# A change to a kernel

A Trainium2 kernel in raw Bass. Each change is traced through the code before it is run; then its result is given, and at the end why.

## The inputs

From the reference program:

~~~python
D_MODEL = 1024
BATCH = 1
SEQ = 2048
DEPTH = 1
DEC_BATCH = 8
DEC_SEQ = 4
PAST_LEN = 16384
PAGE_SIZE = 128
M_HEADS = 4
M_QK_DIM = 64
M_V_DIM = 128
M_WIDTH = M_HEADS * M_V_DIM
M_CHUNK = 128
FORGET_BIAS = 3.0
A_HEADS = 8
A_KV_HEADS = 2
A_GROUP = A_HEADS // A_KV_HEADS
A_HEAD_DIM = 64
A_WIDTH = A_HEADS * A_HEAD_DIM
WINDOW = 128
ROPE_THETA = 10000.0
D_FF = 2816
CONV_W = 3
EPS = 1e-6
SPLIT_SIZES = (M_HEADS * M_QK_DIM, M_HEADS * M_QK_DIM, M_WIDTH, M_WIDTH, M_HEADS, M_HEADS,
               A_WIDTH, A_KV_HEADS * A_HEAD_DIM, A_KV_HEADS * A_HEAD_DIM, 2 * D_MODEL)
D_IN_PROJ = sum(SPLIT_SIZES)
kernel_name = "hybrid_mlstm_swa_convffn_step"
F32 = jnp.float32
_drawn_inputs = setup_inputs
def setup_inputs(seed: int = 0) -> dict:
    key = jax.random.key(seed)
    ks = jax.random.split(key, 24)
    nrm = jax.random.normal
    D = D_MODEL
    return {
        "x_prompt": nrm(ks[0], (BATCH, SEQ, D), F32),
        "x_sample": nrm(ks[1], (DEC_BATCH, DEC_SEQ, D), F32),
        "state_mlstm_C": 0.5 * nrm(ks[2], (DEPTH, DEC_BATCH, M_HEADS, M_QK_DIM, M_V_DIM), F32),
        "state_mlstm_n": 0.5 * nrm(ks[3], (DEPTH, DEC_BATCH, M_HEADS, M_QK_DIM), F32),
        "state_mlstm_m": nrm(ks[4], (DEPTH, DEC_BATCH, M_HEADS), F32),
        "cache_swa_k": nrm(ks[5], (DEPTH, DEC_BATCH, WINDOW, A_KV_HEADS, A_HEAD_DIM), F32),
        "cache_swa_v": nrm(ks[6], (DEPTH, DEC_BATCH, WINDOW, A_KV_HEADS, A_HEAD_DIM), F32),
        "state_ffn_conv": nrm(ks[7], (DEPTH, DEC_BATCH, CONV_W - 1, 2 * D_FF), F32),
        "g_mix": 1.0 + 0.05 * nrm(ks[8], (DEPTH, D), F32),
        "w_in": nrm(ks[9], (DEPTH, D, D_IN_PROJ), F32) * D ** -0.5,
        "b_igate": 0.1 * nrm(ks[10], (DEPTH, M_HEADS), F32),
        "b_fgate": FORGET_BIAS + 0.5 * nrm(ks[11], (DEPTH, M_HEADS), F32),
        "g_mhead": 1.0 + 0.05 * nrm(ks[12], (DEPTH, M_HEADS, M_V_DIM), F32),
        "a_sinks": 0.5 * nrm(ks[13], (DEPTH, A_KV_HEADS, A_GROUP), F32),
        "w_a": nrm(ks[14], (DEPTH, M_WIDTH, D), F32) * M_WIDTH ** -0.5,
        "w_b": nrm(ks[15], (DEPTH, A_WIDTH, D), F32) * A_WIDTH ** -0.5,
        "w_out": nrm(ks[16], (DEPTH, D, D), F32) * D ** -0.5,
        "g_ffn": 1.0 + 0.05 * nrm(ks[17], (DEPTH, D), F32),
        "w_up": nrm(ks[18], (DEPTH, D, 2 * D_FF), F32) * D ** -0.5,
        "w_conv": nrm(ks[19], (DEPTH, CONV_W, 2 * D_FF), F32) * CONV_W ** -0.5,
        "b_conv": 0.02 * nrm(ks[20], (DEPTH, 2 * D_FF), F32),
        "w_down": nrm(ks[21], (DEPTH, D_FF, D), F32) * D_FF ** -0.5,
        "g_final": 1.0 + 0.05 * nrm(ks[22], (D,), F32),
    }
def setup_inputs(seed=0):
    import zlib
    import numpy as np
    out = dict(_drawn_inputs(seed))
    spreads = {}
    factors = {'g_mhead': 3.567, 'a_sinks': 122.508, 'b_conv': 3.761}
    for name, (base, spread) in spreads.items():
        noise = np.random.default_rng([zlib.crc32(name.encode()), seed]).standard_normal(out[name].shape)
        drawn = base * np.exp(spread * noise) if base else spread * noise
        out[name] = __import__('jax').numpy.asarray(drawn.astype(out[name].dtype))
    for name, factor in factors.items():
        out[name] = (out[name] * factor).astype(out[name].dtype)
    return out
~~~

## The kernel

This version passes the check below. Parts that the changes do not touch are left out, as marked.

~~~python
import math
from contextlib import ExitStack
import concourse.bass as bass
from concourse import mybir
F32 = mybir.dt.float32
F32R = mybir.dt.float32r
ALU = mybir.AluOpType
ACT = mybir.ActivationFunctionType
AX = mybir.AxisListType
P = 128
D = 1024
KT = D // P
SEQ = 2048
CHUNKS = SEQ // P
SEQS, STEPS = 8, 4
SAMP = SEQS * STEPS
# ... lines 17 to 22 left out
FT = FF // P
# ... lines 24 to 28 left out
def constants():
# ... lines 30 to 53 left out
    at, n = {}, 0
    for k, v in parts.items():
        at[k] = (n, n + v.shape[1])
        n += v.shape[1]
    return at, np.concatenate([np.asarray(v, np.float32) for v in parts.values()], 1)
# ... lines 59 to 65 left out
PIECES = [(c, s0 + c - c0, 264 if c == 1536 else 256) for c0, s0, w in ROWS for c in range(c0, c0 + w - 8, 256)]
WRAWS = 3
def project_phase(nc, a, scratch, ctx, ev, sb, pb, next_ev):
    def wait(engine, name, count):
        if not (isinstance(count, int) and count <= 0):
            engine.wait_ge(ev(name), count)
# ... lines 72 to 74 left out
    low, high = scratch["low"], scratch["high"]
    k8 = lambda t: t.rearrange("p (k c) -> p k c", k=KT)
    ident, ones = high[:, 8720:8848], high[:, 8848:8976]
# ... lines 78 to 112 left out
    def _(sp):
# ... lines 114 to 118 left out
        def weights(j):
            if j >= NP:
                return
            _, c0, w = PIECES[j]
# ... lines 123 to 135 left out
        def weights_again(j):
            _, c0, w = PIECES[j]
# ... lines 138 to 146 left out
        def ahead():
# ... lines 148 to 151 left out
            for u in range(GRAWS):
                at = KT * TB + KT * P * u
# ... lines 154 to 193 left out
    def _(pe):
# ... lines 195 to 206 left out
        def sample_row(r):
# ... lines 208 to 210 left out
            _, w = samp_rows[r]
# ... lines 212 to 239 left out
    def _(act):
# ... lines 241 to 255 left out
        def w_high(j):
            if j >= NP:
                return
            c0, _, w = PIECES[j]
            wait(act, f"w_in{j % WRAWS}", 16 * (j // WRAWS + 1))
            act.activation(wh[:, :, c0:c0 + w], raw[j % WRAWS][:, :, 0:w], ACT.Copy).then_inc(ev("w_hi"), 1)
# ... lines 262 to 288 left out
    def _(dve):
# ... lines 290 to 319 left out
        def w_low(j):
            if j >= NP:
                return
            c0, _, w = PIECES[j]
# ... lines 324 to 357 left out
    def _(pool):
# ... lines 359 to 373 left out
SPANS = 5
TB = (SEQ + SAMP) // SPANS
MO = 4
SGN = MO + 2 * KT
GUNITS = SPANS * SGN
# ... lines 379 to 394 left out
def mixer_phase(nc, a, scratch, ctx, ev, sb, pb, next_ev):
    def wait(engine, name, count):
        if not (isinstance(count, int) and count <= 0):
            engine.wait_ge(ev(name), count)
# ... lines 399 to 402 left out
    low, high = scratch["low"], scratch["high"]
    at = [0]
# ... lines 405 to 411 left out
    K = lambda name, r=P: cst[0:r, CAT[name][0]:CAT[name][1]]
# ... lines 413 to 502 left out
    def _(sp):
# ... lines 504 to 654 left out
    def unit_high(act, u):
# ... lines 656 to 659 left out
        act.activation(wh[u % GWS][:], raw[u % GRAWS], ACT.Copy).then_inc(ev("gw_hi"), 1)
# ... lines 661 to 672 left out
    def units_act(act, n, k):
        for u, h in PLACES[n][k]:
            last = (u + 1) % SGN == 0 and u + 1 < GUNITS
# ... lines 676 to 717 left out
    def gates_dve(dve):
        dve.wait_ge(ev("gz_in"), 48)
        dve.tensor_tensor(gz[:], gz[:], bc(small_b[:, None, :], [P, N, 8]), ALU.add).then_inc(ev("gz_ready"), 1)
# ... lines 721 to 735 left out
    def gates_act(act):
# ... lines 737 to 739 left out
        act.activation(gn[:], gn[:], ACT.Ln, bias=1.0).then_inc(ev("gl_ready"), 1)
# ... lines 741 to 793 left out
    def run_pe_last(pe):
        pe.wait_ge(ev("cmx_ready"), 1)
        pe.matmul(p3[:, W4:2 * W4], K("last"), flat(cmx[:]), start=True, stop=True)
        pe.matmul(p3[:, 2 * W4:3 * W4], K("last"), flat(ball[:, 0:CHUNKS, :]), start=True, stop=True).then_inc(ev("lastv_done"), 1)
# ... lines 798 to 806 left out
    def run_dve_max(dve):
        dve.wait_ge(ev("run_ready"), 1)
        for i in range(7):
            src, dst, at = run[i % 2][0:W4], run[1 - i % 2][0:W4], P // 2
# ... lines 811 to 820 left out
    def run_dve_states(dve):
        dve.wait_ge(ev("lastv_ready"), 1)
        for c in range(CHUNKS):
# ... lines 824 to 826 left out
            dve.tensor_tensor(m0all[:, c + 1, :], mlall[:, c, :], lastv[:, 1, c, :], ALU.add).then_inc(ev("m0_step"), 1)
# ... lines 828 to 842 left out
    def run_act_all(act):
# ... lines 844 to 848 left out
        act.activation(decall[DK:P], exall[DK:P, 3, :, 1:4:2], ACT.Copy).then_inc(ev("decall_ready"), 1)
    def run_act_out(act):
        act.wait_ge(ev("nmt_tr"), 1)
        act.activation(run[0][0:W4, 0:P], p3[0:W4, 0:P], ACT.Copy).then_inc(ev("nmt_ready"), 1)
# ... lines 853 to 869 left out
    def mix_pe_last(pe, n, q, last="last"):
# ... lines 871 to 873 left out
        pe.matmul(P_LAST, K(last), bm[:], start=True, stop=True).then_inc(ev("last_done"), 1)
# ... lines 875 to 991 left out
    def mix_dve_last(dve, n, q):
# ... lines 993 to 1000 left out
        dve.tensor_tensor(m0[:], m0[:], P_LAST[:, 0:4], ALU.add).then_inc(ev("m_ready"), 1)
    def mix_dve_sm(dve, n, q, i):
# ... lines 1003 to 1005 left out
        dve.scalar_tensor_tensor(sm[i][:], p45[:].rearrange("p a (b c) -> p (a b) c", b=2), SCALE,
                                 bc(band[:, None, :], [P, AG, 256]), ALU.mult, ALU.add).then_inc(ev("sm_ready"), 1)
# ... lines 1008 to 1015 left out
    def mix_dve_pn(dve, n, q, i):
        wait(dve, "p_ready", 2 * n - 1 + i)
        dve.tensor_tensor(sden[i][:], ske[i][:], sum_[i][:], ALU.add).then_inc(ev("sden_ready"), 1)
# ... lines 1019 to 1051 left out
    def mix_dve_h2(dve, n, q):
        wait(dve, "hq_ready", n)
        dve.tensor_reduce(hv[:], hq[:], AX.X, ALU.add).then_inc(ev("hv1_ready"), 1)
        wait(dve, "hv1_ready", n)
        dve.tensor_scalar(hv[:], hv[:], 1.0 / DV, EPS, ALU.mult, ALU.add).then_inc(ev("hv2_ready"), 1)
# ... lines 1057 to 1067 left out
    def mix_act_tr(act, n, q):
        wait(act, "aq_tr", n)
        wait(act, "sc_done", 2 * n - 2)
        act.activation(aqs[:] if n == S else aqt[:], p45[:, 1, :].rearrange("p (a b) -> p a b", a=4), ACT.Copy).then_inc(ev("aqt_ready"), 1)
        wait(act, "k_tr", n)
        act.activation(kts[:] if n == S else ktr[:, q, :], P_KT, ACT.Copy).then_inc(ev("kt_ready"), 1)
        wait(act, "qk_tr", n)
        wait(act, "inter_done", n - 1)
        act.activation(qkt[:], p45[:, 0, :].rearrange("p (a b) -> p a b", a=4), ACT.Copy).then_inc(ev("qkt_ready"), 1)
# ... lines 1077 to 1109 left out
    def mix_act_pt(act, n, q, i):
        wait(act, "p_tr", 2 * n - 1 + i)
        wait(act, "pv_done", 2 * n - 2 + i)
        act.activation(pt[:], p45[:].rearrange("p a (b c) -> p (a b) c", b=4), ACT.Copy).then_inc(ev("pt_ready"), 1)
    def mix_act_st(act, n, q):
        wait(act, "s_tr", n)
        wait(act, "intra_done", n - 1)
        act.activation(st[:], p3[:].rearrange("p (a b) -> p a b", a=4), ACT.Copy).then_inc(ev("st_ready"), 1)
    def mix_act_hm(act, n, q):
        wait(act, "hm_tr", n)
        hh_stored(act, n - 2, q)
        act.activation(ht[q][:, 0:4, :], p3[:].rearrange("p (a b) -> p a b", a=4), ACT.Copy).then_inc(ev("hmt_ready"), 1)
# ... lines 1122 to 1126 left out
    def mix_pool_v(pool, n, q):
        rows_ready(pool, n)
        wait(pool, "pv_done", 2 * n - 2)
        pool.tensor_tensor(var[:, q], ar[q][:, 640:768].rearrange("p (h d) -> p h d", h=KVH), bc(K("ones")[:, 0:1, None], [P, KVH, HD]), ALU.mult).then_inc(ev("vr_ready"), 1)
# ... lines 1131 to 1153 left out
    def samp_act_kc(act):
        act.wait_ge(ev("kc_tr"), 1)
        act.activation(kct, p45[:].rearrange("p a (b c) -> p (a b) c", b=4), ACT.Copy).then_inc(ev("kct_ready"), 1)
# ... lines 1157 to 1200 left out
    def samp_dve_pn(dve):
        t = sm[0][:].rearrange("p a b -> p (a b)")[:, 0:2 * (P + SAMP)].rearrange("p (g c) -> p g c", g=KVH)
        wait(dve, "p_ready", 2 * S - 1)
        dve.tensor_tensor(sden[0][:, 0:KVH], ske[0][:, 0:KVH], sum_[0][:, 0:KVH], ALU.add).then_inc(ev("sden_ready"), 2)
# ... lines 1205 to 1215 left out
    def samp_act_pt(act):
        wait(act, "p_tr", 2 * S - 1)
        act.activation(ptn[0:SAMP, 256:512], p45[0:SAMP, 0, 256:512], ACT.Copy)
        act.activation(ptn[:, 0:256], p45[:, 0, 0:256], ACT.Copy).then_inc(ev("pt_ready"), 2)
# ... lines 1220 to 1298 left out
    def gated_dve(dve):
        _, gated, heads, _, ghd = ahead_of_ffn(scratch)
# ... lines 1301 to 1307 left out
    def _(pe):
# ... lines 1309 to 1364 left out
    def _(dve):
# ... lines 1366 to 1390 left out
        dve.tensor_reduce(sinkr[:], sinkj[:], AX.X, ALU.add).then_inc(ev("sinkr_ready"), 1)
# ... lines 1392 to 1454 left out
    def _(act):
# ... lines 1456 to 1505 left out
    def _(pool):
# ... lines 1507 to 1533 left out
SPANS = 5
TB = (SEQ + SAMP) // SPANS
MO = 4
SGN = MO + 2 * KT
RAWS = 3
PAIRS = 3
START = (0, 696, 1392, SEQ + SAMP)
WIDE = 348
END = PAIRS - 1
WIDTH = [(START[p + 1] - START[p]) // 2 for p in range(PAIRS)]
WEND = SEQ - START[END]
UW = 2 + WEND + SEQS * (2 + STEPS)
QUAD = 512
RING = 6
TILE = list(range(GT * GROUPS, FT)) + list(range(GT * GROUPS))
PARTS = (4, 4, 4, 4, 4, 2)
# ... lines 1550 to 1556 stand in the diff
FRESH, LAST_IN = (0, 1), (2, 3, 5, 6)
NQ = len(PRODUCTS)
XT_AT = {"b11": 0, "b21": 1, "b22": 2, "t1": 3, "t2": 4, "t3": 5, "t4": 6}
def halves(t0, t1):
    out = []
    for h in range(BLOCKS):
        lo, hi = max(t0, h * PT), min(t1, h * PT + PT, SEQ)
        if lo < hi:
            out.append((h, lo - h * PT, hi - h * PT, lo - t0))
# ... lines 1566 to 1568 left out
def span_halves(b):
    return halves(TB * b, TB * b + TB)
def pair_halves(p):
    return halves(START[p], START[p + 1])
def plan():
# ... lines 1574 to 1576 left out
    for p in range(PAIRS):
        at = 0
        for part in range(len(PARTS)):
# ... lines 1580 to 1582 left out
            at = stop
            units += [("down", p, KT * part + o) for o in range(KT)]
    return units
PLAN = plan()
AT = {u: v for v, u in enumerate(PLAN)}
C_UNITS = SPANS * 2 * KT
DONE, FIRST, CHUNK = [], [0], []
for _v, (_kind, _b, _i) in enumerate(PLAN):
# ... lines 1591 to 1595 left out
DOWN_AT = [v for v, u in enumerate(PLAN) if u[0] == "down"]
DOWN_N = {v: i for i, v in enumerate(DOWN_AT)}
def banks():
    bank, before, count, at = [], [], [0] * 8, 0
    for v, (kind, b, i) in enumerate(PLAN):
        mine = []
        if kind in ("branch", "out"):
# ... lines 1603 to 1609 left out
        before.append([count[m] for m in mine])
        for m in mine:
            count[m] += 1
        if kind != "down":
            closed = list(count)
    return bank, before, closed
BANK, BEFORE, CLOSED = banks()
def split_until(v):
    return min(FIRST[v + 1] + AHEAD_W - (1 if v < C_UNITS else 0), len(CHUNK))
def part_of(r):
    return next(p for p in range(len(PARTS)) if r < BEGIN[p + 1])
def behind(n):
    return AT["q", n, NQ - 1] + 1
def posts():
# ... lines 1624 to 1630 stand in the diff
            out.setdefault(v + k, []).extend((name, n) for name in names)
# ... lines 1632 to 1647 stand in the diff
    return ([high[:, KT * P * i:KT * P * i + KT * P] for i in range(RAWS)], tile(at, MO), tile(at + MO * TB, KT),
            [high[:, AHEAD_G + TB * j:AHEAD_G + TB * j + TB] for j in range(2)], scratch["ghd"][:])
AHEAD_G = 8264
HIGH = 9424
def ffn_phase(nc, a, scratch, ctx, ev, sb, pb, next_ev):
    def wait(engine, name, count):
        if not (isinstance(count, int) and count <= 0):
            engine.wait_ge(ev(name), count)
    hhs, sgs, xrs, xns, sums = scratch["mixed"], scratch["gates"], scratch["x_res"], scratch["x_norm"], scratch["sums"]
    raw, sgm, heads, gates0, ghd = ahead_of_ffn(scratch)
    low, high = scratch["low"], scratch["high"]
    eps, spare = sb("f_eps", [P, 1]), sb("f_spare", [P, 1])
# ... lines 1660 to 1666 left out
    with ExitStack() as early:
        es = lambda n, s, d=F32: early.enter_context(nc.sbuf_tensor(n, s, d))
        es("f_gap", [P, 2 * XT - KT * TB * 3 - 2 * TB * (KT - 1)])
        xspan = [k8(low[:, 0:KT * TB]), es("f_xspan", [P, KT, TB])]
# ... lines 1671 to 1682 left out
    xres = low[:, 0:KT * W2].rearrange("p (k t) -> p k t", k=KT)
    at = KT * W2
    ones, taps = low[:, at:at + P], low[:, at + P:at + P + 8 * FT].rearrange("p (f c) -> p f c", f=FT)
# ... lines 1686 to 1690 left out
    at = RAWS * KT * P + MO * TB
    u = [high[:, at + UW * s:at + UW * s + UW] for s in range(2)]
    stage = [high[:, at:at + 2 * W2], nrm[:, 0:2 * W2]]
    at += 2 * UW
    c = [high[:, at + W2 * s:at + W2 * s + W2] for s in range(2)]
    tsum = high[:, at:at + 4 * WIDE].rearrange("p (j t) -> p j t", j=4)
    at += 2 * W2
    a22 = [quad(at), quad(4 * QUAD)]
    slot["s1"], slot["s2"] = quad(AHEAD_G), quad(AHEAD_G + QUAD)
    assert at + QUAD <= AHEAD_G and AHEAD_G + 2 * QUAD <= HIGH
    fsq, facc = [nrm[:, WIDE * i:WIDE * i + WIDE] for i in range(2)], nrm[:, 2 * WIDE:4 * WIDE]
    def role(n, name):
        return a22[n % 2] if name == "a22" else slot[name]
    def role_event(n, name):
        if name == "a22":
# ... lines 1706 to 1712 stand in the diff
    def shifted(p, flat, t, j):
        w = WEND if p == END else 2 * WIDTH[p]
        out = [(flat[:, 0:w], t[:, j:j + w])]
        if p == END:
            out.append((flat[:, w:w + SAMP].rearrange("p (s j) -> p s j", s=SEQS), samp(t)[:, :, j:j + STEPS]))
# ... lines 1718 to 1720 left out
    def pieces(p, t, h):
        w = WIDTH[p]
        if p < END or h == 0:
# ... lines 1724 to 1731 left out
    def evacuated(engine, v, i):
        engine.wait_ge(ev(f"ps_read{BANK[v][i]}"), BEFORE[v][i] + 1)
    def chunk_ready(engine, e):
        v, k = CHUNK[e]
        kind, n, i = PLAN[v]
        if kind in ("branch", "out"):
            engine.wait_ge(ev(f"w_in{v % RAWS}"), 16 * (v // RAWS + 1))
        elif kind == "down":
            d = DOWN_N[v]
            engine.wait_ge(ev(f"d_in{d % 3}"), sum(16 * pieces_of(i) for i in range(d % 3, d + 1, 3)))
# ... lines 1742 to 1747 left out
    def down_pieces(d):
        _, p, i = PLAN[DOWN_AT[d]]
# ... lines 1750 to 1763 left out
        kind, n, i = PLAN[v]
        if kind in ("branch", "out"):
# ... lines 1766 to 1775 left out
    prep_low = {v + 1: x for v, x in prep_at.items()}
    post = posts()
    sums_at = {}
    for _n in range(FT):
        for _j, _which in ((1, (1, 3)), (2, (2,)), (6, (4,))):
            e = QC[_n][_j]
            v = next(v for v in range(len(PLAN)) if split_until(v) > e) - 1
            sums_at.setdefault(v, []).extend((_n, w) for w in _which)
    norm_at = {}
    for _b in range(SPANS):
        _v = AT["branch", _b + 1, 0] if _b + 1 < SPANS else AT["q", 0, 2]
        norm_at[_b] = _v
    span4_at = {AT["q", 0, 5]: (0, 1), AT["q", 0, 6]: (2, 3), AT["q", 1, 1]: (4, 5), AT["q", 1, 3]: (6, 7)}
    fin_sq, fin_y = {}, {}
    for _p in range(1, PAIRS):
        _n = FT * _p
        for x in range(2 * KT):
            fin_sq.setdefault(AT["q", _n + x // 2 // NQ, x // 2 % NQ], []).append((_p - 1, x))
        for k, (g, j) in enumerate(((2, 2), (2, 4), (2, 5), (3, 0), (3, 1), (3, 3), (3, 4), (3, 6))):
            fin_y[AT["q", _n + g, j]] = (_p - 1, k)
# ... lines 1796 to 1803 stand in the diff
    issue = {}
    for e in range(len(CHUNK)):
        v, k = CHUNK[e]
        kind, n, i = PLAN[v]
        if kind in ("branch", "out"):
            if k == 0 and v >= RAWS:
                issue.setdefault(max(v - 4, 0), []).append(("unit", v))
            continue
        early = 8 if kind == "down" else 9 if n <= FT else 11
        at_unit = next(w for w in range(len(PLAN)) if FIRST[w + 1] > max(e - early, 0))
        if kind == "down":
            issue.setdefault(at_unit, []).append(("down", DOWN_N[v]))
        elif n >= FT:
            issue.setdefault(at_unit, []).append(("role", n, PRODUCTS[i][0]))
# ... lines 1818 to 1824 left out
    def _(sp):
# ... lines 1826 to 1834 left out
        def load_down(d):
            wait(sp, "w_lo", FIRST[DOWN_AT[d - 3]] + 1 if d >= 3 else 2 * C_UNITS)
            for x, src in down_pieces(d):
                sp.dma_start(down_raw[d % 3][:, x:x + src.shape[-1]], src).then_inc(ev(f"d_in{d % 3}"), 16)
        def load_role(n, name):
# ... lines 1840 to 1844 left out
            elif name in ("a11", "a12", "s3"):
                wait(sp, "h_lo", KT * SPANS)
# ... lines 1847 to 1867 left out
        def heads_in(b):
            wait(sp, "mm_done", DONE[AT["branch", b - 1, KT - 1]])
# ... lines 1870 to 1875 left out
        def gates_in(b, o):
            wait(sp, "mixed_lo", KT * (b - 1) + o + 1)
            sp.dma_start(gate_pairs[o].rearrange("p (s t) -> p s t", s=2), sgs[b, MO + 2 * o:MO + 2 * o + 2].rearrange("s p t -> p s t")
                         ).then_inc(ev(f"sg_in{o}"), 16)
        def residual(b):
            if b >= 2:
                wait(sp, "xn_out", 32 * (b - 1))
            for h, lo, hi, x in span_halves(b):
                sp.dma_start(xspan[b % 2][:, :, x:x + hi - lo],
                             a["xb"][h].rearrange("k p t -> p k t")[:, :, lo:hi]).then_inc(ev("xr_in"), 16)
        def span_out(b, j):
            evacuated(sp, AT["out", b, MO * j + MO - 1], 0)
            sp.dma_start(xrs[:, MO * j:MO * j + MO, TB * b:TB * b + TB], xspan[b % 2][:, MO * j:MO * j + MO, :]).then_inc(ev("x1_out"), 16)
        def normed_out(b, j):
            wait(sp, "rinv_used", KT * b + MO * (j + 1))
            sp.dma_start(xns[:, MO * j:MO * j + MO, TB * b:TB * b + TB], xspan[b % 2][:, MO * j:MO * j + MO, :]).then_inc(ev("xn_out"), 16)
# ... lines 1892 to 1907 left out
        def result(p, k):
            sp.wait_ge(ev("y_ready"), KT * p + k + 1)
            for h, lo, hi, x in pair_halves(p):
                sp.dma_start(a["o_y"][h, k][:, lo:hi], xres[:, k, x:x + hi - lo]).then_inc(ev(f"y_out{k // MO}"), 16)
        stored = lambda p: 16 * MO * sum(len(pair_halves(i)) for i in range(p))
        def xres_in(p, j):
            if p == 0:
                sp.wait_ge(ev("xn_out"), 32 * SPANS)
            else:
                sp.wait_ge(ev(f"y_out{j}"), stored(p))
            sp.wait_ge(ev("x1_out"), 32 * SPANS)
            w2 = 2 * WIDTH[p]
            sp.dma_start(xres[:, MO * j:MO * j + MO, 0:w2], xrs[:, MO * j:MO * j + MO, START[p]:START[p + 1]]).then_inc(ev(f"xres_in{j}"), 16)
        for o in range(1, 4):
            gates_in(0, o)
        for v, (kind, b, i) in enumerate(PLAN):
# ... lines 1924 to 1974 left out
        for k in range(0, KT, 2):
            sp.wait_ge(ev("y_ready"), KT * END + k + 2)
# ... lines 1977 to 1980 left out
        for j in range(2):
            sp.wait_ge(ev(f"y_out{j}"), stored(END))
# ... lines 1983 to 1987 left out
    def _(pe):
        def product(out, e0, K, xhi, xlo, start=True, stop=True, low=None, at=0, last=0):
            cut = lambda t, k: ring_slot(t, e0 + k // 4)[:, P * (k % 4):P * (k % 4) + P]
            for lo, hi in ((0, K - last), (K - last, K)):
                for k in range(lo, hi):
                    if k % 4 == 0:
                        wait(pe, "w_hi", e0 + k // 4 + 1)
                    if low:
                        wait(pe, low, at + k + 1)
# ... lines 1997 to 2003 left out
            mm.then_inc(ev("mm_done"), 1)
        def column_sum(b):
            wait(pe, "acc_ready", KT * (b + 1))
            wait(pe, "rt_ready", b)
            pe.matmul(stp[:, 0:TB], ones, acc, start=True, stop=True).then_inc(ev("st_done"), 1)
        def final_sum(p):
# ... lines 2010 to 2019 stand in the diff
                    wait(pe, "h_lo", KT * (b + 1))
# ... lines 2021 to 2027 stand in the diff
                        wait(pe, "seeded", SEED_AT[v, s] + 1)
                    if kind == "branch":
                        product(ps[n][:, 0:TB], FIRST[v] + s, MO, lambda k: hh[:, MO * s + k, :], lambda k: hl[:, MO * s + k, :],
                                low="h_lo" if v == 0 else None, at=MO * s)
                    else:
                        part, w = i // KT, WIDTH[b]
                        g0 = FT * b + BEGIN[part]
                        if i % KT == 0 and s == 0:
                            wait(pe, "g_lo", g0 + PARTS[part])
                        cut = lambda x, k: gh[(g0 + k) % SLOTS_G][x][:, w * s:w * s + w]
                        product(ps[n][:, 0:w], FIRST[v], PARTS[part], lambda k: cut(0, k), lambda k: cut(1, k),
                                start=not seeded(v))
# ... lines 2040 to 2047 stand in the diff
                if n % FT == 0 and i == 0:
                    wait(pe, "x_lo", 12 * (p + 1))
                if n == 0 and i in FRESH:
                    wait(pe, f"ps_read{bank}", CLOSED[bank])
                if i == 0:
# ... lines 2053 to 2074 left out
    def _(act):
        def w_high(e):
            src, w = chunk_source(e)
            chunk_ready(act, e)
            if e >= RING:
                wait(act, "mm_done", DONE[CHUNK[e - RING][0]])
            act.activation(ring_slot(wh, e, w), src, ACT.Copy).then_inc(ev("w_hi"), 1)
        def square(b, o):
            evacuated(act, AT["out", b, o], 0)
            wait(act, "acc_ready", KT * b + o - 1)
            act.activation(sq[o % 2], xspan[b % 2][:, o, :], ACT.Square).then_inc(ev("sq_ready"), 1)
        def root(b):
            act.wait_ge(ev("st_done"), b + 1)
            wait(act, "rinv_used", KT * b)
            act.activation(rinv, stp[:, 0:TB], ACT.Sqrt, bias=eps[:], scale=1.0 / D).then_inc(ev("rt_ready"), 1)
# ... lines 2090 to 2099 left out
        def h_high(b, k):
# ... lines 2101 to 2104 left out
            act.activation(hh[:, k, :], sgm[:, k, :] if k < MO else head_of(b, k), ACT.Copy).then_inc(ev("h_hi"), 1)
        def mixed_high(b, o):
            wait(act, "mixed", KT * b + o + 1)
            act.activation(mh[:, o, :], gate_tile(o, 0), ACT.Copy).then_inc(ev("mixed_hi"), 1)
        def prep_high(p, k):
            n, w = 4 * p + k, WIDTH[p]
            st = stage[n % 2].rearrange("p (h t) -> p h t", h=2)
            act.wait_ge(ev(f"stage_in{n % 2}"), 16 * (n // 2 + 1))
            if p == 0 and k == 0:
                act.wait_ge(ev("mm_done"), DONE[AT["branch", SPANS - 1, KT - 1]])
                act.wait_ge(ev("mixed_lo"), KT * SPANS)
                act.wait_ge(ev("xn_out"), 32 * (SPANS - 1))
            elif k == 0:
# ... lines 2118 to 2123 stand in the diff
            w = WIDTH[pair_of(n)]
            act.wait_ge(ev("mm_done"), group_done(n, 0))
            wait(act, "e_seeded", n)
            if n == 0:
                wait(act, "ps_read1", CLOSED[1])
            act.activation(ps[1][:, 0:w], ps[0][:, 0:w], ACT.Copy).then_inc(ev("b_seeded"), 1)
        def seventh(n):
            w = WIDTH[pair_of(n)]
            act.wait_ge(ev("mm_done"), group_done(n, 1))
            wait(act, "c21_ready", n)
            act.activation(value[:, 0:w], ps[2][:, 0:w], ACT.Copy).then_inc(ev("q7_ready"), 1)
        def next_seeds(n):
            w = WIDTH[pair_of(n)]
            act.wait_ge(ev("mm_done"), group_done(n, 2))
# ... lines 2138 to 2141 left out
            act.activation(ps[3][:, 0:w], ps[1][:, 0:w], ACT.Copy).then_inc(ev("d_seeded"), 1)
            wait(act, "c21_ready", n)
            act.activation(ps[4][:, 0:w], ps[1][:, 0:w], ACT.Copy, scale=-1.0).then_inc(ev("e_seeded"), 1)
        def c11(n):
            w = WIDTH[pair_of(n)]
            act.wait_ge(ev("mm_done"), group_done(n, 3))
            wait(act, "conv0", n)
            wait(act, "tail_ready", 2 * n)
            act.activation(u[0][:, 2:2 + w], ps[0][:, 0:w], ACT.Copy).then_inc(ev("c11_ready"), 1)
        def c12(n):
            act.wait_ge(ev("mm_done"), group_done(n, 6))
            wait(act, "conv0", n)
            wait(act, "tail_ready", 2 * n)
# ... lines 2155 to 2180 stand in the diff
        def gelu(n):
            w2 = 2 * WIDTH[pair_of(n)]
            act.wait_ge(ev("conv0"), n + 1)
            act.activation(c[0][:, 0:w2], c[0][:, 0:w2], ACT.Gelu).then_inc(ev("gelu_ready"), 1)
        def g_high(n):
            p = pair_of(n)
            w2 = 2 * WIDTH[p]
            act.wait_ge(ev("hid_ready"), n + 1)
            if n >= SLOTS_G:
                old = n - SLOTS_G
                act.wait_ge(ev("mm_done"), last_down(pair_of(old), part_of(old % FT)))
            act.activation(gh[n % SLOTS_G][0][:, 0:w2], c[0][:, 0:w2], ACT.Copy).then_inc(ev("g_hi"), 1)
        def final_square(p, x):
            k, s = x // 2, x % 2
            w = WIDTH[p]
            evacuated(act, AT["down", p, KT * (len(PARTS) - 1) + k], s)
            if p < END and x == 0:
                act.wait_ge(ev("x_lo"), 12 * (p + 2))
            wait(act, "facc_ready", 2 * KT * p + x - 1)
            act.activation(fsq[x % 2][:, 0:w], xres[:, k, w * s:w * s + w], ACT.Square).then_inc(ev("fsq_ready"), 1)
        def final_root(p):
# ... lines 2202 to 2208 stand in the diff
            act.activation(t, t, ACT.Identity, scale=gfin[:, k:k + 1]).then_inc(ev("y_weighted"), 1)
        h_high(0, 0)
        w_high(0)
        w_high(1)
        for k in range(1, KT):
            h_high(0, k)
        for e in range(2, FIRST[2]):
            w_high(e)
# ... lines 2217 to 2225 stand in the diff
                elif i == 2:
                    seventh(b)
                elif i == 3:
                    next_seeds(b)
                elif i == 4:
                    c11(b)
# ... lines 2232 to 2237 stand in the diff
                if name == "taps0":
                    scaled(n, 0)
                if name == "product":
# ... lines 2241 to 2255 stand in the diff
                    if i == 2:
                        outgates(b + 1)
                    if 3 <= i < 7:
                        for k in (2 * i - 6, 2 * i - 5):
                            h_high(b + 1, (k + MO) % KT)
            if kind == "branch" and b > 0 and i == 1:
                if b == 1:
                    act.wait_ge(ev("f_par"), 16 * (3 + BLOCKS))
                    act.wait_ge(ev("fones_ready"), 1)
# ... lines 2265 to 2270 stand in the diff
                final_square(p, x)
            if v in fin_root:
                final_root(fin_root[v])
            if kind == "down" and b == END and i // KT + 1 == len(PARTS):
                for x in (2 * (i % KT), 2 * (i % KT) + 1):
                    final_square(END, x)
# ... lines 2277 to 2279 left out
        final_root(END)
        for k in range(0, KT, MO):
            act.wait_ge(ev("y_ready"), KT * END + k + MO)
            for h, lo, hi, x in pair_halves(END)[1:]:
                act.dma_start(a["o_y"][h, k:k + MO].rearrange("k p t -> p k t")[:, :, lo:hi], xres[:, k:k + MO, x:x + hi - lo]
                              ).then_inc(ev("ys_out"), 16)
    @block.vector
    def _(dve):
# ... lines 2288 to 2291 left out
        def weight_sum(n, w):
            if w == 1:
# ... lines 2294 to 2296 left out
                if n == 0:
                    dve.wait_ge(ev("mixed_lo"), KT * SPANS)
# ... lines 2299 to 2314 left out
            dve.tensor_tensor(slot[f"s{w}"], x, y, ALU.add).then_inc(ev("sum_ready"), 1)
# ... lines 2316 to 2325 left out
        def mixed_low(b, o):
            wait(dve, "mixed_hi", KT * b + o + 1)
            dve.tensor_tensor(ml[:, o, :], gate_tile(o, 0), mh[:, o, :].bitcast(F32), ALU.subtract).then_inc(ev("mixed_lo"), 1)
# ... lines 2329 to 2337 left out
        def prep_sums(p, k):
# ... lines 2339 to 2343 left out
            if k == 0 and p > 0:
                dve.wait_ge(ev("g_lo"), FT * p)
# ... lines 2346 to 2351 left out
            dve.tensor_tensor(t4, b21, t2, ALU.add).then_inc(ev("t_ready"), 1)
# ... lines 2353 to 2362 left out
        def c22(n):
            dve.wait_ge(ev("mm_done"), group_done(n, 4))
# ... lines 2365 to 2370 left out
        def c21(n):
            dve.wait_ge(ev("mm_done"), group_done(n, 5))
# ... lines 2373 to 2387 left out
        def product(n):
# ... lines 2389 to 2391 left out
            dve.tensor_tensor(c[0][:, 0:w2], c[0][:, 0:w2], c[1][:, 0:w2], ALU.mult).then_inc(ev("hid_ready"), 1)
        def g_low(n):
# ... lines 2394 to 2396 left out
            dve.tensor_tensor(lo[:, 0:w2], c[0][:, 0:w2], hi[:, 0:w2].bitcast(F32), ALU.subtract).then_inc(ev("g_lo"), 1)
        def final_invert(p):
            w = WIDTH[p]
            dve.wait_ge(ev("frt_ready"), 2 * p + 2)
# ... lines 2401 to 2403 left out
        def y_normed(p, k):
# ... lines 2405 to 2407 left out
            dve.scalar_tensor_tensor(t, t, gfin[:, k:k + 1], two(facc)[:, :, 0:w], ALU.mult, ALU.mult).then_inc(ev("y_ready"), 1)
# ... lines 2409 to 2418 left out
        split = FIRST[2]
        residuals = 0
        for v, (kind, b, i) in enumerate(PLAN):
# ... lines 2422 to 2431 left out
            split = max(split, split_until(v))
# ... lines 2433 to 2441 left out
            if kind == "branch":
                wait(dve, "sg_ready", KT * b + i + 1)
                dve.wait_ge(ev("mm_done"), DONE[v] - 1)
                dve.tensor_tensor(gate_tile(i, 0), gate_tile(i, 0), ps[BANK[v][0]][:, 0:TB], ALU.mult).then_inc(ev(f"ps_read{BANK[v][0]}"), 1)
                if i:
                    mixed_low(b, i - 1)
                dve.wait_ge(ev("mm_done"), DONE[v])
                dve.tensor_tensor(gate_tile(i, 1), gate_tile(i, 1), ps[BANK[v][1]][:, 0:TB], ALU.mult).then_inc(ev(f"ps_read{BANK[v][1]}"), 1)
                if b > 0 and 2 <= i < 6:
                    if i == 2:
                        invert(b - 1)
                    for k in (2 * i - 4, 2 * i - 3):
                        x_normed(b - 1, k)
            elif kind == "out":
                if i == 0:
# ... lines 2457 to 2465 stand in the diff
                            h_gate(b + 1, k)
                        h_low(b + 1, (k + MO) % KT)
            elif kind == "down":
                part, o = i // KT, i % KT
                w = WIDTH[b]
                if part == 0 and o % MO == 0:
                    dve.wait_ge(ev(f"xres_in{o // MO}"), 16 * (b + 1))
                for s in range(0 if seeded(v) else 2):
                    dve.wait_ge(ev("mm_done"), DONE[v] - 1 + s)
                    t = xres[:, o, w * s:w * s + w]
                    dve.tensor_tensor(t, ps[BANK[v][s]][:, 0:w], t, ALU.add).then_inc(ev(f"ps_read{BANK[v][s]}"), 1)
            if v in span4_at:
                if v == min(span4_at):
                    invert(SPANS - 1)
# ... lines 2480 to 2492 left out
        for k in range(KT):
            dve.wait_ge(ev("y_weighted"), k + 1)
            t = two(xres[:, k, 0:2 * w])
            dve.tensor_tensor(t, t, two(facc)[:, :, 0:w], ALU.mult).then_inc(ev("y_ready"), 1)
    @block.gpsimd
    def _(pool):
# ... lines 2499 to 2501 left out
        def mix(b, o):
            for i in range(2):
                evacuated(pool, AT["branch", b, o], i)
            pool.tensor_tensor(gate_tile(o, 0), gate_tile(o, 0), gate_tile(o, 1), ALU.add).then_inc(ev("mixed"), 1)
        def total(b, o):
            wait(pool, "sq_ready", KT * b + o + 1)
            if o:
                wait(pool, "acc_ready", KT * b + o)
                pool.tensor_tensor(acc, acc, sq[o % 2], ALU.add).then_inc(ev("acc_ready"), 1)
# ... lines 2511 to 2531 left out
        def final_total(p, x):
# ... lines 2533 to 2536 left out
            if k:
                wait(pool, "facc_ready", 2 * KT * p + x - 1)
                pool.tensor_tensor(t, t, fsq[x % 2][:, 0:w], ALU.add).then_inc(ev("facc_ready"), 1)
# ... lines 2540 to 2543 left out
        for v, (kind, b, i) in enumerate(PLAN):
# ... lines 2545 to 2563 left out
def build(nc, a):
# ... lines 2565 to 2576 left out
        def ev(name):
            if name not in events:
                events[name] = nc.alloc_semaphore(tag + name)
            return events[name]
        return ev, events
    (ev_a, all_a), (ev_m, all_m), (ev_f, _) = (events_of(t) for t in ("a_", "m_", "f_"))
# ... lines 2583 to 2586 left out
    with ExitStack() as outer:
        for name, width in (("low", 2 * KT * TB), ("high", HIGH), ("ghd", MO)):
            scratch[name] = outer.enter_context(nc.sbuf_tensor("both_" + name, [P, width], F32))
# ... lines 2590 to 2649 left out
    for k, shape in outs.items():
# ... lines 2651 to 2664 left out
~~~

## The check

Each version is built for the chip and then run in the instruction-level simulator with its race detector on. The run must end, and the outputs must be finite and agree with the reference within bounds. A version can fail by a data race, a semaphore race, a deadlock, NaN or inf, wrong values, a read of memory that it has not written, or a refusal by the build. The simulator fills memory that was never written with NaN and refuses most reads of bytes that still belong to an earlier tile.

## Change 1, to the kernel above

~~~diff
--- before.py
+++ after.py
@@ -1550,7 +1550,7 @@
 BEGIN = [sum(PARTS[:p]) for p in range(len(PARTS) + 1)]
 SLOTS_G = 6
 BANKS_C, BANKS_D = 6, 3
-STAT = 7
+STATS = (7, 6)
 SEEDED = 4
 PRODUCTS = (("a11", "b11", 0), ("s3", "t3", 2), ("s2", "t2", 1), ("a12", "b21", 0), ("s1", "t1", 3), ("a22", "t4", 4), ("s4", "b22", 3))
 SUM_ORDER = (1, 3, 2, 4)
@@ -1624,7 +1624,7 @@
     out = {}
     for n in range(FT * PAIRS):
         v = behind(n)
-        steps = (("c12", "taps1"), ("taps0",), ("product",), ("high",), ("low",))
+        steps = (("c12", "taps1"), ("taps0",), (), (), ("product",), ("high",), ("low",))
         if PLAN[v][0] == "down":
             steps = (("c12", "taps1"), ("taps0", "product"), ("high", "low"))
         for k, names in enumerate(steps):
@@ -1632,16 +1632,12 @@
     return out
 def seeded(v):
     kind, p, i = PLAN[v]
-    return kind == "down" and p < END and i // KT >= SEEDED
-SEEDS = [(v, s) for v in range(len(PLAN)) if seeded(v) for s in range(2)]
+    return kind == "down" and p < END and i // KT >= SEEDED or kind == "out" and p == SPANS - 1
+SEEDS = [(v, s) for v in range(len(PLAN)) if seeded(v) for s in range(len(BANK[v]))]
 SEED_AT = {x: i for i, x in enumerate(SEEDS)}
 SEEDED_AT = {}
-for _v in range(len(PLAN)):
-    if seeded(_v):
-        for _s in range(2):
-            _w = _v - 1 if _s else _v - 2
-            _w = (_w, 0) if _s else (_w, 1)
-            SEEDED_AT.setdefault(_w, []).append((_v, _s))
+for _v, _s in SEEDS:
+    SEEDED_AT.setdefault((_v - 1, 0) if _s else (_v - 2, 1), []).append((_v, _s))
 def ahead_of_ffn(scratch):
     high, at = scratch["high"], RAWS * KT * P
     tile = lambda x, k: high[:, x:x + k * TB].rearrange("p (k t) -> p k t", k=k)
@@ -1706,7 +1702,7 @@
             return f"in_a22_{n % 2}", 16 * (n // 2 + 1)
         return f"in_{name}", 16 * (n + 1 - (FT if name in ("s1", "s2", "s4") else 0))
     ps = [pb(f"f_ps{i}", [P, 512]) for i in range(8)]
-    stp = ps[STAT]
+    stp = ps[STATS[0]]
     block = ctx.enter_context(nc.Block())
     def samp(t):
         return t[:, 2 + WEND:UW].rearrange("p (s j) -> p s j", s=SEQS)
@@ -1796,8 +1792,8 @@
     fin_sum = {AT["q", FT * p + 1, 6]: p - 1 for p in range(1, PAIRS)}
     fin_root = {AT["q", FT * p + 2, 0]: p - 1 for p in range(1, PAIRS)}
     fin_invert = {AT["q", FT * p + 2, 1]: p - 1 for p in range(1, PAIRS)}
-    used_before = lambda p: max(BEFORE[v][s] + 1 for v in range(len(PLAN)) if PLAN[v][0] == "down" and PLAN[v][1] <= p
-                                for s in range(2) if BANK[v][s] == STAT)
+    used_before = lambda p, m: max(BEFORE[v][s] + 1 for v in range(len(PLAN)) if PLAN[v][0] == "down" and PLAN[v][1] <= p
+                                   for s in range(2) if BANK[v][s] == m)
     y_out_at = {v + 1: x for v, x in fin_y.items()}
     xres_at = {AT["q", FT * p + 3 + j, 2]: (p, j) for p in range(1, PAIRS) for j in range(2)}
     xres_at.update({AT["q", 3, j]: (0, j) for j in range(2)})
@@ -2010,10 +2006,10 @@
             w = WIDTH[p]
             wait(pe, "facc_ready", 2 * KT * (p + 1))
             wait(pe, "rt_ready", SPANS)
-            wait(pe, f"ps_read{STAT}", used_before(p))
+            wait(pe, "frt_ready", 2 * p)
             for s in range(2):
-                wait(pe, "frt_ready", 2 * p + s)
-                pe.matmul(stp[:, 0:w], ones, facc[:, WIDE * s:WIDE * s + w], start=True, stop=True).then_inc(ev("fst_done"), 1)
+                wait(pe, f"ps_read{STATS[s]}", used_before(p, STATS[s]))
+                pe.matmul(ps[STATS[s]][:, 0:w], ones, facc[:, WIDE * s:WIDE * s + w], start=True, stop=True).then_inc(ev("fst_done"), 1)
         for v, (kind, b, i) in enumerate(PLAN):
             if kind in ("branch", "down"):
                 if kind == "branch" and i == 0 and b > 0:
@@ -2021,7 +2017,7 @@
                 for s in range(2):
                     n = BANK[v][s]
                     wait(pe, f"ps_read{n}", BEFORE[v][s])
-                    if kind == "down" and n == STAT:
+                    if kind == "down" and n in STATS:
                         wait(pe, "rt_ready", SPANS)
                         wait(pe, "frt_ready", 2 * b)
                     if seeded(v):
@@ -2040,8 +2036,11 @@
             elif kind == "out":
                 n = BANK[v][0]
                 wait(pe, f"ps_read{n}", BEFORE[v][0])
+                if seeded(v):
+                    wait(pe, "seeded", SEED_AT[v, 0] + 1)
                 product(ps[n][:, 0:TB], FIRST[v], KT, lambda k: mh[:, k, :], lambda k: ml[:, k, :],
-                        low="mixed_lo" if i == 0 else None, at=KT * b, last=2 if i == 0 else 0)
+                        low="mixed_lo" if i == 0 else None, at=KT * b, last=2 if i == 0 else 0,
+                        start=not seeded(v))
             else:
                 n, p = b, pair_of(b)
                 w, (name, x, bank) = WIDTH[p], PRODUCTS[i]
@@ -2118,6 +2117,8 @@
                 act.wait_ge(ev("mm_done"), group_done(FT * p - 1, NQ - 1))
             act.activation(xth[:, 0, k, 0:w], st[:, 0, 0:w], ACT.Copy).then_inc(ev("x_hi"), 1)
             act.activation(xth[:, 1:3, k, 0:w], st[:, 1, 0:2 * w].rearrange("p (j t) -> p j t", j=2), ACT.Copy).then_inc(ev("x_hi"), 1)
+        def prep_sums_high(p, k):
+            n, w = 4 * p + k, WIDTH[p]
             act.wait_ge(ev("t_ready"), n + 1)
             act.activation(xth[:, 3:7, k, 0:w], tsum[:, :, 0:w], ACT.Copy).then_inc(ev("x_hi"), 1)
         def first_seed(n):
@@ -2155,26 +2156,31 @@
             for t, f in pieces(pair_of(n), u[0], 1):
                 ins = act.activation(t, f(ps[3]), ACT.Copy)
             ins.then_inc(ev("c12_ready"), 1)
+        def kept_in(v, s):
+            kind, p, i = PLAN[v]
+            return xspan[p % 2][:, i, :] if kind == "out" else xres[:, i % KT, WIDTH[p] * s:WIDTH[p] * s + WIDTH[p]]
         def seed(v, s):
-            _, p, i = PLAN[v]
-            w, o = WIDTH[p], i % KT
-            evacuated(act, AT["down", p, i - KT], s)
-            wait(act, f"ps_read{BANK[v][s]}", BEFORE[v][s])
-            if BANK[v][s] == STAT:
+            kind, p, i = PLAN[v]
+            m, t = BANK[v][s], kept_in(v, s)
+            if kind == "out":
+                act.wait_ge(ev("xr_in"), 16 * sum(len(span_halves(b)) for b in range(SPANS)))
+            else:
+                evacuated(act, AT["down", p, i - KT], s)
+            wait(act, f"ps_read{m}", BEFORE[v][s])
+            if m in STATS:
                 act.wait_ge(ev("rt_ready"), SPANS)
                 wait(act, "frt_ready", 2 * p)
-            act.activation(ps[BANK[v][s]][:, 0:w], xres[:, o, w * s:w * s + w], ACT.Copy).then_inc(ev("seeded"), 1)
+            act.activation(ps[m][:, 0:t.shape[-1]], t, ACT.Copy).then_inc(ev("seeded"), 1)
         def unseed(v, s):
-            _, p, i = PLAN[v]
-            w, o = WIDTH[p], i % KT
-            act.wait_ge(ev("mm_done"), DONE[v] - 1 + s)
-            act.activation(xres[:, o, w * s:w * s + w], ps[BANK[v][s]][:, 0:w], ACT.Copy).then_inc(ev(f"ps_read{BANK[v][s]}"), 1)
+            t = kept_in(v, s)
+            act.wait_ge(ev("mm_done"), DONE[v] - (len(BANK[v]) - 1 - s))
+            act.activation(t, ps[BANK[v][s]][:, 0:t.shape[-1]], ACT.Copy).then_inc(ev(f"ps_read{BANK[v][s]}"), 1)
         def scaled(n, s):
             p, f = pair_of(n), tile_of(n)
             act.wait_ge(ev("c21_ready" if s else "c12_ready"), n + 1)
             if not s:
                 act.wait_ge(ev("c11_ready"), n + 1)
-            wait(act, "g_lo", n)
+            wait(act, "hid_ready" if s else "g_lo", n)
             for o, t in shifted(p, c[s], u[s], 2):
                 ins = act.activation(o, t, ACT.Identity, bias=taps[:, f, 4 * s + 3:4 * s + 4], scale=taps[:, f, 4 * s + 2:4 * s + 3])
             ins.then_inc(ev(f"scaled{s}"), 1)
@@ -2202,7 +2208,7 @@
             w = WIDTH[p]
             for s in range(2):
                 act.wait_ge(ev("fst_done"), 2 * p + s + 1)
-                act.activation(facc[:, WIDE * s:WIDE * s + w], stp[:, 0:w], ACT.Sqrt, bias=eps[:], scale=1.0 / D).then_inc(ev("frt_ready"), 1)
+                act.activation(facc[:, WIDE * s:WIDE * s + w], ps[STATS[s]][:, 0:w], ACT.Sqrt, bias=eps[:], scale=1.0 / D).then_inc(ev("frt_ready"), 1)
         def weighted(k):
             act.wait_ge(ev("fsq_ready"), 2 * KT * END + 2 * k + 2)
             t = xres[:, k, 0:2 * WIDTH[END]]
@@ -2217,9 +2223,6 @@
         gates(0, 0)
         split = FIRST[2]
         for v, (kind, b, i) in enumerate(PLAN):
-            for e in range(split, split_until(v)):
-                w_high(e)
-            split = max(split, split_until(v))
             if kind == "q":
                 if i == 1:
                     first_seed(b)
@@ -2232,6 +2235,9 @@
             for name, n in post.get(v, ()):
                 if name == "c12":
                     c12(n)
+            for e in range(split, split_until(v)):
+                w_high(e)
+            split = max(split, split_until(v))
             for name, n in post.get(v, ()):
                 if name == "taps1":
                     scaled(n, 1)
@@ -2241,15 +2247,15 @@
                     gelu(n)
                 if name == "high":
                     g_high(n)
+            if v and PLAN[v - 1][0] == "branch":
+                mixed_high(*PLAN[v - 1][1:])
             for s in range(2):
-                if seeded(v):
+                if seeded(v) and s < len(BANK[v]):
                     unseed(v, s)
                 for x in SEEDED_AT.get((v, s), ()):
                     seed(*x)
             if v + 1 < len(PLAN) and PLAN[v + 1][0] == "branch":
                 gates(*PLAN[v + 1][1:])
-            if v and PLAN[v - 1][0] == "branch":
-                mixed_high(*PLAN[v - 1][1:])
             if kind == "out":
                 square(b, i)
                 if b + 1 < SPANS:
@@ -2265,6 +2271,8 @@
                 root(b - 1)
             if v == AT["q", 0, 3]:
                 root(SPANS - 1)
+            if v in prep_low:
+                prep_sums_high(*prep_low[v])
             if v in prep_at:
                 prep_high(*prep_at[v])
             for p, x in fin_sq.get(v, ()):
@@ -2457,9 +2465,10 @@
                     mixed_low(b, KT - 1)
                     residuals += len(span_halves(b))
                     dve.wait_ge(ev("xr_in"), 16 * residuals)
-                dve.wait_ge(ev("mm_done"), DONE[v])
-                t = xspan[b % 2][:, i, :]
-                dve.tensor_tensor(t, ps[BANK[v][0]][:, 0:TB], t, ALU.add).then_inc(ev(f"ps_read{BANK[v][0]}"), 1)
+                if not seeded(v):
+                    dve.wait_ge(ev("mm_done"), DONE[v])
+                    t = xspan[b % 2][:, i, :]
+                    dve.tensor_tensor(t, ps[BANK[v][0]][:, 0:TB], t, ALU.add).then_inc(ev(f"ps_read{BANK[v][0]}"), 1)
                 if b + 1 < SPANS and 3 <= i < 7:
                     for k in (2 * i - 6, 2 * i - 5):
                         if k < MO:
~~~

### Trace

1. The hunks, in order.
- `STATS = (7, 6)`: the final column sums take two PSUM banks.
- `posts`: two empty steps go before "product" on a q unit.
- `seeded`, `SEEDS`, `SEEDED_AT`: the "out" units of span 4 become seeded.
- `stp` stays bank 7.
- `used_before` gains a bank argument.
- `final_sum`: one bank per half.
- PE `down` and `out`: waits on `STATS`, `seeded`, and `start=not seeded(v)`.
- `prep_high` is split; `prep_sums_high` runs at `prep_low`.
- `seed`/`unseed` are generalised over `kept_in`.
- `scaled(n, 1)` waits on `hid_ready` in place of `g_lo`.
- `final_root` reads `ps[STATS[s]]`.
- `w_high` moves behind the q work and `c12`.
- `mixed_high` moves ahead of unseed and seed.
- DVE skips its add for a seeded out.

2. Banks. `BANKS_C, BANKS_D = 6, 3`; the allocation lines are left out. The products use banks up to 4 and `stp` is 7, so banks 0–5 for C units and 5–7 for down fit. A branch takes two banks and an out one: 24 per span, a multiple of 6. In span 4, branch 5 has 4,5, branch 6 has 0,1 and branch 7 has 2,3. Outs 0..7 then have 4,5,0,1,2,3,4,5. None is in `STATS`, so an out seed skips the `rt_ready` wait of 5, which could not be met there.

3. Seed order against `SEED_AT`. An out v has only s=0, seeded at `(v-2, 1)`. Out 0 is seeded at branch 6, out 1 at branch 7, out 2 at out 0, and out 7 at out 5. For down units the keys `(v-2,1)` and `(v-1,0)` equal the old ones. ACT issues (v,0), (v,1), (v+1,0), the order of `SEEDS`, so count `SEED_AT+1` names the right seed. `unseed` waits `DONE[v] - (len(BANK[v]) - 1 - s)`: DONE−1 and DONE for down, DONE for out. These are right, and `s < len(BANK[v])` stops a second out unseed.

4. Does a seed overwrite a bank in use? `wait(act, f"ps_read{m}", BEFORE[v][s])` holds it. Out 0, bank 4, needs branch 5 read by DVE, whose gate came from ACT at branch 4. Out 2, bank 0, at ACT step out 0, needs branch 6. Out 4, bank 2, needs branch 7, whose gates ACT issues at branch 6. Out 6, bank 4, needs out 0, which ACT unseeded at its own step. No cycle, and no two engines meet in a bank.

5. Do the written bits let a `start=False` product add? The PSUM page of the Trainium skill says a matmul without `first_mm` adds where the bit is set and that ACT writes leave bits alone. The last product in each bank before span 4's outs was `start=True` over 0:TB, or out 0/1 accumulating over the same 416 columns. The seed covers `t.shape[-1]` = 416. For seeded down units the width is 348 in pairs 0 and 1, and `final_sum(0)` in bank 6 also covers 348. The bits cover every seeded column.

6. The residual under the out seed. `kept_in` gives `xspan[0][:, i, :]` for span 4. ACT waits on `xr_in` at 16 times the sum over all spans, every load, so a partial count cannot pass it. Could ACT hang at branch 6? `residual(4)` needs `xn_out` 96, that is spans 0..2; span 2 is normalised by DVE in branch 3. The SP step that issues `residual(4)` is left out. Were it behind something that needs ACT past branch 6, it would hang; no printed line puts it there. This stays as residual risk.

7. The out path on ACT. At step out 0, `mixed_high(4,7)` now precedes `unseed`. DVE's `mixed_low(b, KT - 1)` feeds PE's `mixed_lo` wait, so in the old order unseed would have waited on PE for a tile not yet copied. The move closes that. `mixed_high(4,7)` needs the pool's mix, which needs both DVE reads of branch 7; they depend on nothing later.

8. Readers of the result. `square` and `span_out` use `evacuated`, met now by ACT's increment. ACT waits on each out's own `ps_read` in `square` before the next out, so the last increment covers the earlier writes for SP. DVE writes xspan[0] again only after `invert`, behind the chain `rt_ready`, `st_done`, `acc_ready`, `sq_ready`. Increments of one `ps_read` by DVE and then ACT are ordered through PE's `BEFORE` wait.

9. Two statistic banks. For pair p, PE waits `frt_ready` 2p, then `used_before(p, 7)` and `used_before(p, 6)`, all reads of down units through pair p. The next pair's down units and seeds in either bank wait `frt_ready` 2(p+1). ACT's Sqrt of half 0 writes facc[0:w] after `fst_done` 2p+1, while PE may read the other half from WIDE up: disjoint bytes, and different banks. Before END, `final_root` of pair p runs at group FT*(p+1)+2. `final_sum(END)` finds 6 and 7 drained.

10. Post steps. With behind(n-1) = q(n,0), taps0 is at q(n,1), product at q(n,4), high at q(n,5), low at q(n,6), and behind(n) follows. `scaled(n,0)` waits `g_lo` n, reached one step earlier or more. `scaled(n,1)` overwrites `c[1]`, whose last reader is `product(n-1)`: `hid_ready` ≥ n covers it, while `g_low` reads only `c[0]`. `c11(n)` at i=4 needs `conv0` n, from taps0 at q(n,1). Where a down follows, the three-step form is unchanged, and the previous group's low is already issued at q(n,6).

11. `w_high` moved. `first_seed`, `seventh`, `next_seeds`, `c11` and `c12` at step v wait for unit v−1. Its chunks lie below FIRST[v], and `split_until(v-1)` is at least that, so they were made before. DVE's `w_low` at v waits longer but owes those functions only work of earlier steps. For outs, `w_high` still precedes unseed.

12. `prep_sums_high`. The `x_hi` order stays two, one, two, one, because at a step `prep_sums_high` of the previous k precedes `prep_high`. DVE's sum and low lines are left out; a low keyed to `prep_low` is at the same step as the ACT copy, and `t_ready` n+1 guards the read of `tsum`. `tsum` aliases `c`, but the next `scaled` comes after PE's `x_lo` 12(p+1), so after those reads. The name `w` is defined in the new function.

13. Weighing. No printed line yields a race, a wrong count or an uncovered bank. The riskiest new access is ACT's write of span 4's residual into a bank lately used by a branch, closed by `wait(act, f"ps_read{m}", BEFORE[v][s])` and by the full `xr_in` count. What remains is the unseen SP position of `residual(4)`, where a hang would be the first fault, and the unseen DVE order of prep sums. The forecast is a pass.

Verdict before the run: it passes the check (chance of passing: 82 in 100).

### Result

The version passed the check. It also gave the right result on a Trainium2 chip.

## Why change 1 passed

A near version deadlocked:

~~~text
DeadlockException: Deadlock detected!
simulate(): machine quiescent with 15 timeline(s) still parked — deadlock:
  Core 0: PE waits for DVE, DVE waits for ACT, ACT waits for PE.
  Core 0: PE is stuck at I-16704 (Matmult, kernel.py:1994): f_mixed_lo (Sem106) is 39 and must be >= 40. DVE I-34545 (TensorTensor, kernel.py:2336) would add 1, but DVE is stuck at it.
  Core 0: DVE is stuck at I-34545 (TensorTensor, kernel.py:2336): f_mixed_hi (Sem183) is 39 and must be >= 40. ACT I-29052 (Activation, kernel.py:2107) would add 1, but comes 3 instructions after I-29047, where ACT is stuck.
[cut]
~~~

From that version to this one:

~~~diff
--- before.py
+++ after.py
@@ -2248,4 +2248,6 @@
                 if name == "high":
                     g_high(n)
+            if v and PLAN[v - 1][0] == "branch":
+                mixed_high(*PLAN[v - 1][1:])
             for s in range(2):
                 if seeded(v) and s < len(BANK[v]):
@@ -2255,6 +2257,4 @@
             if v + 1 < len(PLAN) and PLAN[v + 1][0] == "branch":
                 gates(*PLAN[v + 1][1:])
-            if v and PLAN[v - 1][0] == "branch":
-                mixed_high(*PLAN[v - 1][1:])
             if kind == "out":
                 square(b, i)
~~~

The most fragile place is ACT's step for the first `out` unit of span 4, now that its sum is seeded. There `unseed` waits on `mm_done` at `DONE[v]`, so ACT stops until PE ends that product. PE's product has `low="mixed_lo" if i == 0 else None, at=KT * b`, and its last k needs 8·4 + 7 + 1 = 40. DVE's `mixed_low(b, KT - 1)` waits for `mixed_hi` 40, which ACT's `mixed_high(4, 7)` supplies.

The passing version issues `mixed_high(*PLAN[v - 1][1:])` before the `unseed` loop, so ACT pays that debt before it waits.

The near version has the call after the loop and after `gates`. Its message shows the cycle: PE at `f_mixed_lo` 39 of 40, DVE at `f_mixed_hi` 39 of 40, and the supplying Activation I-29052 three instructions after I-29047, where ACT is stuck. That I-29047 belongs to `unseed` is likely; the message does not name its wait.

In the kernel before the change DVE did this addition, and `mixed_high` already stood before ACT's first wait on the product, in `square`. The deciding rule comes from the code and the message: an in-order engine must issue what a product needs before waiting for that product.

The trace in hindsight. The forecast was right. Step 7 decided it: it named the `unseed`, PE, `mixed_low`, `mixed_high` cycle that the near run then showed. Recounted: 416 columns, 24 banks per span, `xn_out` 96, seed order, `frt_ready` 2(p+1) and post steps. Step 2 rested on the left-out bank lines, step 6 on the unseen place of `residual(4)`, step 12 on unseen DVE lines. The pass settles the hang doubts of steps 6 and 12 for this program in the simulator, and the chip run gave the right result.

To carry over. When an evacuation moves to another in-order engine, check that the engine issues everything the awaited product still needs, down to the last tile, before its new wait.
